# A change to a kernel

A Trainium2 kernel in raw Bass. Each change is traced through the code before it is run; then its result is given, and at the end why.

## The inputs

From the reference program:

~~~python
D_MODEL = 1024
BATCH = 1
SEQ = 512
DEPTH = 2
GRID_W = 64
CTX_LEN = 256
EPS = 1e-6
N_MOD = 6
HY_WIDTH = 512
HY_ORDER = 2
HY_BANDS = 16
HY_EMB = 1 + 2 * HY_BANDS
HY_FFN = 64
SHORT_K = 3
HY_FAST_DECAY = 0.3
HY_SLOW_DECAY = 1.5
HY_TARGET = 1e-2
MLA_HEADS = 8
QK_NOPE = 64
QK_ROPE = 32
V_DIM = 64
Q_LORA = 384
KV_LORA = 256
ROPE_PAIRS = QK_ROPE // 4
ROPE_BASE = 10000.0
ATTN_SCALE = (QK_NOPE + QK_ROPE) ** -0.5
Q_BLOCK = 128
N_GROUPS = 8
EXP_PER_GROUP = 8
N_EXPERTS = N_GROUPS * EXP_PER_GROUP
TOP_K = 2
D_EXPERT = 256
MOE_BLOCK = 128
HY_COLS = (HY_ORDER + 1) * HY_WIDTH
MLA_END = HY_COLS + Q_LORA + KV_LORA + QK_ROPE
IN_COLS = MLA_END + 2 * D_MODEL
kernel_name = "hyena_mla_hier_moe_dit_trunk"
~~~

The reference program's inputs, by name, type and shape:

~~~text
x: float32 [1, 512, 1024]
c: float32 [1, 1024]
ctx: float32 [1, 256, 1024]
c_ctx: float32 [1024]
w_ada: float32 [2, 1024, 6144]
b_ada: float32 [2, 6144]
norm1_g: float32 [2, 1024]
w_in: float32 [2, 1024, 4256]
q_norm_g: float32 [2, 384]
kv_norm_g: float32 [2, 256]
w_uq: float32 [2, 384, 768]
w_ukv: float32 [2, 256, 1024]
sc_w: float32 [2, 3, 1536]
sc_b: float32 [2, 1536]
flt_w1: float32 [2, 33, 64]
flt_b1: float32 [2, 64]
flt_freq: float32 [2, 64]
flt_w2: float32 [2, 64, 64]
flt_b2: float32 [2, 64]
flt_w3: float32 [2, 64, 2048]
flt_bias: float32 [2, 2, 512]
w_hy_o: float32 [2, 512, 1024]
w_mla_o: float32 [2, 512, 1024]
w_out: float32 [2, 1024, 1024]
norm2_g: float32 [2, 1024]
w_router_g: float32 [2, 1024, 8]
b_router_g: float32 [2, 8]
w_router_e: float32 [2, 1024, 64]
b_router_e: float32 [2, 64]
w_gate_e: float32 [2, 64, 1024, 256]
w_up_e: float32 [2, 64, 1024, 256]
w_down_e: float32 [2, 64, 256, 1024]
final_g: float32 [1024]
~~~

## The kernel

This version passes the check below. Parts that the changes do not touch are left out, as marked.

~~~python
import itertools
import math
from contextlib import ExitStack, contextmanager
import concourse.bass as bass
from concourse import mybir
import numpy as np
F32 = mybir.dt.float32
I32 = mybir.dt.int32
ACT = mybir.ActivationFunctionType
ALU = mybir.AluOpType
AX = mybir.AxisListType
P = 128
D = 1024
KC = D // P
SEQ, CTX = 512, 256
TOK = SEQ + CTX
XT, CT = SEQ // P, CTX // P
TT = TOK // P
DEPTH = 2
EPS = 1e-6
N_MOD = 6
# ... lines 22 to 38 left out
NE = NG * EG
DE = 256
SLOTS = 64
# ... lines 42 to 56 left out
def layout_constants():
# ... lines 58 to 63 left out
        part = np.arange(n // step)
# ... lines 65 to 83 left out
    pos = np.stack([r.reshape(-1), col.reshape(-1)], axis=-1).astype(f)
# ... lines 85 to 95 left out
    iota = np.zeros((P, 102), f)
# ... lines 97 to 105 left out
def stage(nc, name, signals, buffers=()):
    with ExitStack() as ctx:
        mine = {n: ctx.enter_context(nc.sbuf_tensor(f"{name}_{n}", shape, dt[0] if dt else F32))
                for n, shape, *dt in buffers}
        sems = {n: nc.alloc_semaphore(f"{name}_{n}") for n in signals}
# ... lines 111 to 142 left out
def prepare_stage(nc, m, a, consts, dram, rows_l, rows_g):
# ... lines 144 to 151 left out
    for _, _, t, _ in items:
# ... lines 153 to 165 left out
    sems = ["c_in", "rows_in", "small_in", "w3_in", "decay0_in", "decay1_in", "dft0_in", "dft1_in", "sil_zeroed", "c_turned", "rows_turned", "cols_kept", "sil_done",
# ... lines 167 to 176 left out
    with stage(nc, "prep", sems, bufs) as (block, s):
        loaded, h_out = [s[f"ada{k}_in"] for k in range(RING)], [s["h0_out"], s["h1_out"]]
        taps_of, f, out, ss, rn = s["g"], s["f"], s["out"], s["ss"], s["rn"]
# ... lines 180 to 187 left out
        def _(sp):
# ... lines 189 to 211 left out
            for t in range(TT):
                src = a["x"][0, t * P:(t + 1) * P] if t < XT else a["ctx"][0, (t - XT) * P:(t - XT + 1) * P]
                sp.dma_start(m.resid[:, t], src).then_inc(m.tokens_in, 16)
        @block.tensor
        def _(pe):
# ... lines 217 to 281 left out
            nc.tensor.transpose(m.ps[:, 3, 0:RG_ALL], s["table"][0:RG_ALL, DEPTH], m.ident[0:RG_ALL, 0:RG_ALL]).then_inc(s["c_turned"], 1)
# ... lines 283 to 339 left out
        def _(act):
            def squares(k):
                for g in range(NF):
                    e, q = divmod(g, HC)
                    act.wait_ge(s["f_done"], NF * k + g + 1)
                    if NF * k + g >= 2:
                        act.wait_ge(s["sq_done"], NF * k + g - 1)
                    nc.scalar.activation(s["sq"][:, g % 2, 0:lengths[k]], taps_of[:, k % 2, e, q, 0:lengths[k]], ACT.Square,
                                         accum_out=ss[:, k % 2, g:g + 1]).then_inc(s["sq_done"], 1)
            def root(k):
                act.wait_ge(s["var_done"], k + 1)
                nc.scalar.activation(rn[:, k % 2], s["var"][:], ACT.Sqrt).then_inc(s["root_done"], 1)
# ... lines 352 to 380 left out
            act.dma_start(m.ident[:], consts["ident"]).then_inc(s["c_in"], 16)
# ... lines 382 to 430 left out
        def _(pool):
            for unit, (k, j) in enumerate(units):
# ... lines 433 to 436 left out
                pool.dma_start(dram["h"][l][t][o, :, :, j], out[:, unit % 2]).then_inc(h_out[unit % 2], 16)
# ... lines 438 to 440 left out
        def _(dve):
# ... lines 442 to 453 left out
            def inverse_norm(k):
                r = rn[:, k % 2]
                dve.wait_ge(s["sq_done"], NF * (k + 1))
                nc.vector.memset(taps_of[:, k % 2, 1, :, 0:1], 0.0)
                nc.vector.tensor_scalar_add(s["var"][:], ss[:, k % 2], EPS).then_inc(s["var_done"], 1)
# ... lines 459 to 579 left out
def mod_row(dram, l, t, part):
    return dram["mod"][l, t, part].partition_broadcast(P)
def gain_row(dram, l, t, k):
    return dram["gain"][l, t, k].partition_broadcast(P)
def first_norm_stage(nc, m, dram, prefetch):
    streams = spans(True)
    work = [(t, at // P + j) for t, at, n in streams for j in range(n // P)]
    NT = len(work)
    sems = ["sq_done", "chain", "root_done", "diag_done", "tr_done", "evac_a", "evac_v", "mod_turned", "mod_kept"]
# ... lines 589 to 591 left out
    with stage(nc, "norm1", sems, bufs) as (block, s):
        @block.sync
        def _(sp):
            sp.wait_ge(s["mod_kept"], 1)
            for l in range(DEPTH):
                sp.dma_start(dram["mod"][l].rearrange("t m (c p) -> (t m c) p", p=P), s["mod"][:, l]).then_inc(m.mod_rows, 16)
            sp.dma_start(dram["gain"].rearrange("l t k (c p) -> (l t k c) p", p=P), s["mod"][0:4 * DEPTH * KC, 2]).then_inc(m.mod_rows, 16)
            prefetch(sp)
        @block.scalar
        def _(act):
            def square(j):
                t, tile = work[j]
                act.wait_ge(m.tokens_in, 16 * TT)
                if j >= 1:
                    act.wait_ge(s["sq_done"], j)
                nc.scalar.activation(s["sq"][:], m.resid[:, tile], ACT.Square, accum_out=s["ss"][:, j:j + 1]).then_inc(s["sq_done"], 1)
            def root(j):
                act.wait_ge(s["chain"], 5 * j + 1)
                nc.scalar.activation(s["r"][:, j:j + 1], s["var"][:, j:j + 1], ACT.Sqrt).then_inc(s["root_done"], 1)
            def keep(t, at, n, past):
                for c in range(0, KC, 2):
                    act.wait_ge(s["tr_done"], past)
                    nc.scalar.activation(m.u[:, c, at:at + n], m.ps[:, c, 0:n], ACT.Identity, scale=m.gain[:, 0, t, 0, c:c + 1],
                                         bias=m.mod[:, 0, t, c:c + 1]).then_inc(s["evac_a"], 1)
# ... lines 616 to 627 left out
        def _(pe):
            for l in range(DEPTH):
                nc.tensor.transpose(m.ps[0:2 * N_MOD * KC, 7, l * P:(l + 1) * P], m.mod[:, l].rearrange("p t n -> p (t n)"), m.ident[:])
            nc.tensor.transpose(m.ps[0:4 * DEPTH * KC, 7, 2 * P:3 * P], m.gain.rearrange("p l t k c -> p (l t k c)"),
                                m.ident[:]).then_inc(s["mod_turned"], 1)
# ... lines 633 to 644 left out
        def _(dve):
            link = Chain(dve, s["chain"])
            def scale(j):
                r, var, tmp = (s[name][:, j:j + 1] for name in ("r", "var", "tmp"))
                dve.wait_ge(s["sq_done"], j + 1)
                link(nc.vector.tensor_scalar(var, s["ss"][:, j:j + 1], 1.0 / D, EPS, ALU.mult, ALU.add))
                dve.wait_ge(s["root_done"], j + 1)
                refined_rsqrt(nc, link, r, var, tmp)
                if j >= 2:
                    dve.wait_ge(s["tr_done"], j - 1)
                nc.vector.tensor_scalar_mul(s["diag"][:, j % 2], m.ident[:], r).then_inc(s["diag_done"], 1)
            def keep(t, at, n, past):
                for c in range(1, KC, 2):
                    dve.wait_ge(s["tr_done"], past)
                    nc.vector.tensor_scalar(m.u[:, c, at:at + n], m.ps[:, c, 0:n], m.gain[:, 0, t, 0, c:c + 1], m.mod[:, 0, t, c:c + 1],
                                            ALU.mult, ALU.add).then_inc(s["evac_v"], 1)
            for j in range(2, NT + 2):
                scale(j - 2)
                if j - 1 in ended:
                    keep(*ended[j - 1], j - 1)
BLEND_SIGNALS = ["g_in", *(f"y{j}_in" for j in range(TT)), "weights_spread", "sum_done", "gain_done", "added", "sq_done", "chain", "root_done", "scaled",
                 "tr_done", "evac_a", "evac_v", "out_done", "out_stored"]
ACT_CHUNKS = 4
def blend(nc, m, l, a, dram, s, homes, streams, out):
    work = [(t, at // P + j) for t, at, n in streams for j in range(n // P)]
    NT = len(work)
    final = out is not None
# ... lines 672 to 685 stand in the diff
        sp.wait_ge(s["late_done"], 1)
        for j, (t, tile) in enumerate(work):
            for k in range(2):
                at = k * TOK + tile * P
                sp.dma_start(y[j][:, k], dram["y"][at:at + P]).then_inc(s[f"y{j}_in"], 16)
        if final:
            for j in range(NT):
                sp.wait_ge(s["out_done"], j + 1)
                sp.dma_start(out[0, j * P:(j + 1) * P], homes["o"][:, j]).then_inc(s["out_stored"], 16)
            sp.wait_ge(s["out_stored"], 16 * NT)
    def gpsimd(pool):
# ... lines 697 to 712 stand in the diff
            if j >= 2:
                pe.wait_ge(s["evac_a"], j - 1)
                pe.wait_ge(s["evac_v"], j - 1)
# ... lines 716 to 721 stand in the diff
            if j >= 2 and not final:
# ... lines 723 to 732 stand in the diff
        def scale(j):
            act.wait_ge(s["chain"], 5 * j + 5)
            if j >= 2:
                act.wait_ge(s["tr_done"], j - 1)
            nc.scalar.mul(scaled[:, j % 2], m.resid[:, work[j][1]], r[:, j:j + 1]).then_inc(s["scaled"], 1)
        def keep(j):
            t, tile = work[j]
            act.wait_ge(s["tr_done"], j + 1)
            for c in range(ACT_CHUNKS):
                last = nc.scalar.activation(homes["u"][:, c, tile * P:(tile + 1) * P], m.ps[:, 4 + 2 * (j % 2) + c // 4, (c % 4) * P:(c % 4 + 1) * P],
# ... lines 743 to 756 stand in the diff
        def variance(j):
            dve.wait_ge(s["sq_done"], j + 1)
            link(nc.vector.tensor_scalar(var[:, j:j + 1], ss[:, j:j + 1], 1.0 / D, EPS, ALU.mult, ALU.add))
        def refine(j):
            dve.wait_ge(s["root_done"], j + 1)
            refined_rsqrt(nc, link, r[:, j:j + 1], var[:, j:j + 1], tmp[:, j:j + 1])
        def gate(j):
            dve.wait_ge(s["sum_done"], j + 1)
            if j >= 2:
                dve.wait_ge(s["added"], j - 1)
            nc.vector.tensor_tensor(gated[:, j % 2], m.ps[:, 2 * (j % 2):2 * (j % 2) + 2].rearrange("p b n -> p (b n)"), g[:, work[j][0]],
                                    ALU.mult).then_inc(s["gain_done"], 1)
        def add(j):
            dve.wait_ge(s["gain_done"], j + 1)
            resid = m.resid[:, work[j][1]]
            nc.vector.tensor_tensor(resid, resid, gated[:, j % 2], ALU.add).then_inc(s["added"], 1)
        def keep(j):
            t, tile = work[j]
            dve.wait_ge(s["tr_done"], j + 1)
            for c in range(ACT_CHUNKS, KC):
                last = nc.vector.tensor_scalar(homes["u"][:, c, tile * P:(tile + 1) * P], m.ps[:, 4 + 2 * (j % 2) + c // 4, (c % 4) * P:(c % 4 + 1) * P],
# ... lines 778 to 785 stand in the diff
            if j < NT:
                gate(j)
            if 1 <= j <= NT:
# ... lines 789 to 799 stand in the diff
    def run(sp):
        sp.dma_start(w[:, g % 2], w_in[l].rearrange("(c p) n -> p c n", p=P)[:, :, g * HW:(g + 1) * HW]).then_inc(loaded[g % 2], 16)
    return run
def hyena_in_stage(nc, m, l, w_in, streams, early, then):
    n_tok = sum(n for _, _, n in streams)
    tiles = n_tok // P
    NT = 3 * HC
    NP = NT // 2
    H, KH = n_tok // 2, KC // 2
# ... lines 809 to 811 left out
    with stage(nc, f"hyin{l}", ["t1_done", "t2_done", "t3_done", "t4_done", "s1_done", "s2_done", "s3_done", "s4_done",
# ... lines 813 to 817 left out
        s1, s2, s4 = (s["s"][:, k] for k in range(3))
# ... lines 819 to 835 left out
        def _(pool):
            for i in range(NP):
# ... lines 838 to 840 left out
                nc.gpsimd.tensor_tensor(s1, a21, a22, ALU.add).then_inc(s["s1_done"], 1)
                pool.wait_ge(s["s1_done"], i + 1)
                before(pool, "p6_done", i)
                nc.gpsimd.tensor_tensor(s2, s1, a11, ALU.subtract).then_inc(s["s2_done"], 1)
# ... lines 845 to 849 left out
        def _(pe):
# ... lines 851 to 865 left out
            for i in range(NP):
# ... lines 867 to 886 left out
                product(B5, s1, t1).then_inc(s["p5_done"], 1)
# ... lines 888 to 897 left out
        def _(act):
# ... lines 899 to 908 left out
            def middle(k):
# ... lines 910 to 912 left out
                nc.scalar.activation(dst[:, 0:n_tok], s["c"][:, (k // 2) % 2, k % 2], ACT.Identity,
                                     scale=col(R_SCW + NT, k), bias=col(R_SCB, k)).then_inc(s["mid_done"], 1)
# ... lines 915 to 1003 left out
def conv_stage(nc, m, l, streams, consts, dram, early, w_in, latent):
# ... lines 1005 to 1009 left out
    sems = ["dft1_in", "idft0_in", "idft1_in", "h1_in", "fwd_done", "other_done", "z_done", "z_joined", "products_done", "u_done", "sine_done", "dve", "y_done", "inv_done", "evac",
            "latent_done", "raw_done", "wkr_in", "swapped"]
    late = [o == 1 and order0[t, half] == i - 2 for i, (t, _, _, o, half) in enumerate(jobs)]
# ... lines 1013 to 1019 left out
    with stage(nc, f"conv{l}", sems, bufs) as (block, s):
# ... lines 1021 to 1033 left out
        def _(pe):
            def forward(i):
                t, at, n, o, half = jobs[i]
# ... lines 1037 to 1040 left out
                if o:
                    pe.wait_ge(s["evac"], order0[t, half] + 1)
# ... lines 1043 to 1057 left out
            def inverse(i):
                t, at, n, o, half = jobs[i]
# ... lines 1060 to 1153 left out
        def _(dve):
            link = Chain(dve, s["dve"])
            def unfold(i):
                t, at, n, o, half = jobs[i]
# ... lines 1158 to 1171 left out
            def products(i):
                t, at, n, o, half = jobs[i]
# ... lines 1174 to 1193 left out
            def sums(i):
                t, at, n, o, half = jobs[i]
# ... lines 1196 to 1223 left out
            def gate(i):
                t, at, n, o, half = jobs[i]
                dve.wait_ge(s["inv_done"], i + 1)
                b = 4
                if o == 0:
                    x = m.x1[:, at // P:(at + n) // P, half * HALF:(half + 1) * HALF]
                    got = m.ps[:, b:b + n // P // 2].rearrange("p b (q c) -> p (b q) c", q=2)
                    nc.vector.tensor_tensor(x, got, x, ALU.mult).then_inc(s["evac"], 1)
# ... lines 1232 to 1248 left out
def qkv_stage(nc, m, l, w_in, w_ukv, consts, streams_q, latent, values, then):
# ... lines 1250 to 1254 left out
    with stage(nc, f"qkv{l}", ["rope_in", "turned", "sq_done",
                               "sum_done", "dve", "root_done", "diag_done", "rows_done", "norm_done", "key_zeroed"],
               [("sq", [P, QC + KVC, TOK]), ("r", [P, sum(tiles_of)]), ("var", [P, sum(tiles_of)]), ("tmp", [P, sum(tiles_of)]),
                ("diag", [P, sum(tiles_of), P]), ("t", [P, 2, SEQ]), ("g", [P, QC])]) as (block, s):
# ... lines 1259 to 1280 left out
                        last = nc.tensor.matmul(m.ps[:, 4 + k, j:j + 1], s["sq"][:, c, j * P:(j + 1) * P], m.ones[:, 0:1],
                                                start=c == first, stop=c == past - 1)
# ... lines 1283 to 1295 left out
        def _(act):
            nc.scalar.mul(s["g"][:], m.cols[:, l, R_QG:R_QG + QC], SCALE)
            def root(turn, k):
                act.wait_ge(s["dve"], 5 * turn + 1)
                part = slice(k * NQ, k * NQ + tiles_of[k])
                nc.scalar.activation(s["r"][:, part], s["var"][:, part], ACT.Sqrt).then_inc(s["root_done"], 1)
# ... lines 1302 to 1346 left out
def attention_stage(nc, m, l, a, streams_q, early, values_w, then):
# ... lines 1348 to 1370 left out
    with stage(nc, f"attn{l}", ["swapped", "key_copied", "v_done", "v_evac", "proj_done", "rot_done", "proj_act", "rotated",
# ... lines 1372 to 1512 left out
        def _(act):
# ... lines 1514 to 1529 left out
            def exponential(u):
# ... lines 1531 to 1534 left out
                nc.scalar.activation(s["p"][:, u % 4, 0:nk], scores_of(u), ACT.Exp, bias=s["nm"][:, u % 2:u % 2 + 1],
                                     accum_out=s["sum"][:, u % 4:u % 4 + 1]).then_inc(s["exp_done"], 1)
# ... lines 1537 to 1554 left out
        def _(dve):
# ... lines 1556 to 1582 left out
            def output(g):
                i, at, k0, nk, past = groups[g]
                dve.wait_ge(s["pv_done"], g + 1)
                nc.vector.tensor_copy(m.ya[:, i, at:at + GQ], m.ps[:, 6, 0:GQ]).then_inc(s["o_done"], 1)
# ... lines 1587 to 1610 left out
def merge_stage(nc, m, l, a, streams, early, then):
    n_tok = sum(n for _, _, n in streams)
# ... lines 1613 to 1617 left out
    with stage(nc, f"merge{l}", ["t1_done", "t2_done", "t3_done", "t4_done", "s1_done", "s2_done", "s3_done", "s4_done",
# ... lines 1619 to 1623 left out
        def blocks(c):
            a11, a12, a21, a22 = (w[:, c % 2, k * KH:(k + 1) * KH] for k in range(4))
            s1, s2, s4 = (s["s"][:, c % 2, k] for k in range(3))
# ... lines 1627 to 1637 left out
        def _(pool):
            def weight_sums(c):
                a11, a12, a21, a22, s1, s2, s3, s4 = blocks(c)
# ... lines 1641 to 1658 left out
        def _(pe):
# ... lines 1660 to 1663 left out
            def gate_products(c):
                a11, a12, a21, a22, s1, s2, s3, s4 = blocks(c)
# ... lines 1666 to 1679 left out
                product(Z, s1, t1).then_inc(s["p5_done"], 1)
# ... lines 1681 to 1773 left out
def out_stage(nc, m, l, dram, streams, early, picks, then):
    work = [(t, at // P + j) for t, at, n in streams for j in range(n // P)]
    NT = len(work)
# ... lines 1777 to 1779 left out
    with stage(nc, f"out{l}", ["g_in", "mm_done", "prod_done", "added", "sq_done", "chain", "root_done", "gained", "utok_done", "tr_done", "ut_done",
# ... lines 1781 to 1785 left out
        def _(sp):
            sp.wait_ge(m.mod_rows, 16 * (DEPTH + 1))
            for t, _, _ in streams:
                for k, src in enumerate((mod_row(dram, l, t, 2), gain_row(dram, l, t, 1), mod_row(dram, l, t, 3))):
                    sp.dma_start(s["g"][:, t, k], src).then_inc(s["g_in"], 16)
            then(sp)
            for j, (t, tile) in enumerate(work):
                sp.wait_ge(s["utok_done"], j + 1)
                sp.dma_start(dram["u"][tile * P:(tile + 1) * P], s["utok"][:, j % 2]).then_inc(u_out[j % 2], 16)
# ... lines 1795 to 1797 left out
        def _(pe):
# ... lines 1799 to 1813 left out
            for j, (t, tile) in enumerate(work):
                if j >= 2:
                    pe.wait_ge(s["prod_done"], j - 1)
                for half in range(2):
                    if j == 0:
                        pe.wait_ge(loaded[half], 16)
# ... lines 1820 to 1827 left out
        def _(act):
            for j, (t, tile) in enumerate(work):
                act.wait_ge(s["added"], j + 1)
                if j >= 1:
                    act.wait_ge(s["sq_done"], j)
                nc.scalar.activation(s["t"][:], m.resid[:, tile], ACT.Square, accum_out=s["ss"][:, j:j + 1]).then_inc(s["sq_done"], 1)
# ... lines 1834 to 1840 left out
        def _(dve):
# ... lines 1842 to 1845 left out
            dve.wait_ge(s["g_in"], 48 * len(streams))
            for j, (t, tile) in enumerate(work):
# ... lines 1848 to 1851 left out
                nc.vector.tensor_tensor(m.resid[:, tile], m.resid[:, tile], s["t"][:], ALU.add).then_inc(s["added"], 1)
                dve.wait_ge(s["sq_done"], j + 1)
                link(nc.vector.tensor_scalar(var, s["ss"][:, j:j + 1], 1.0 / D, EPS, ALU.mult, ALU.add))
# ... lines 1855 to 1860 left out
                nc.vector.scalar_tensor_tensor(u, m.resid[:, tile], r, s["g"][:, t, 1], ALU.mult, ALU.mult).then_inc(s["gained"], 1)
# ... lines 1862 to 1868 left out
def chip_memory(nc, ctx):
    def sb(name, shape, dtype=F32):
        return ctx.enter_context(nc.sbuf_tensor(name, shape, dtype))
    m = Memory()
    m.resid = sb("resid", [P, TT, D])
    m.tokens_in, m.mod_rows = nc.alloc_semaphore("tokens_in"), nc.alloc_semaphore("mod_rows")
    m.ident = sb("ident", [P, P])
    m.ones = sb("ones", [P, P])
    m.cols = sb("cols", [P, DEPTH, R_ALL])
    m.mod = sb("mod", [P, DEPTH, 2, N_MOD * KC])
# ... lines 1879 to 1882 left out
    m.ps = ctx.enter_context(nc.psum_tensor("ps", [P, 8, 512], F32))
    return m
def mixers(nc, m, l, a, consts, dram, late, begun):
    last = l == DEPTH - 1
    streams = spans(not last)
    def buffer(scope, name, shape):
        return scope.enter_context(nc.sbuf_tensor(f"{name}{l}", shape, F32))
    def signals(name, n):
        return [nc.alloc_semaphore(f"{name}{l}_{k}") for k in range(n)]
# ... lines 1892 to 1919 left out
        m.ya = buffer(whole, "ya", [P, HC, TOK])
# ... lines 1921 to 1952 left out
A_ALL = 2 * TOK
# ... lines 1954 to 1956 left out
IOTA_COLS = 102
ROUTER_LOADS = 6
def router_loads(sp, l, a, consts, picks):
# ... lines 1960 to 1963 left out
    sp.dma_start(picks["bias"][:, 0:NG], a["b_router_g"][l].partition_broadcast(P)).then_inc(loaded, 16)
    sp.dma_start(picks["bias"][:, NG:R], a["b_router_e"][l].partition_broadcast(P)).then_inc(loaded, 16)
    sp.dma_start(picks["triu"][:], consts["triu"]).then_inc(loaded, 16)
    sp.dma_start(picks["iota"][:], consts["iota"]).then_inc(loaded, 16)
def router_stage(nc, m, l, streams, picks, then):
    n_tok = sum(n for _, _, n in streams)
    NT = n_tok // P
    R = NG + NE
    LOW = -3.0e38
    sel, pos, cnt, iota = picks["sel"], picks["pos"], picks["cnt"], picks["iota"]
    bias, triu, lg = picks["bias"], picks["triu"], picks["lg"]
    sems = ["dve",
# ... lines 1976 to 1981 left out
    with stage(nc, f"route{l}", sems, bufs) as (block, s):
# ... lines 1983 to 1987 left out
            nc.tensor.matmul(m.ps[:, 6, 0:NT * NE], m.ones[:], s["before"][:, 0:NT].rearrange("p t e -> p (t e)"), start=False, stop=True)
            last = nc.tensor.matmul(m.ps[:, 7, 0:NE], m.ones[:], s["before"][:, NT], start=True, stop=True)
# ... lines 1990 to 2042 left out
            link(nc.vector.tensor_tensor(s["before"][:, 1], s["before"][:, 0], s["both"][:, 0], ALU.add))
            for j in range(1, NT):
                last = nc.vector.tensor_tensor(s["before"][:, j + 1], s["before"][:, j], s["both"][:, j], ALU.add)
# ... lines 2046 to 2070 left out
            link(nc.vector.tensor_scalar(s["late"][:], listed, -float(TOK), -float(TOK), ALU.is_ge, ALU.mult))
            nc.vector.scalar_tensor_tensor(m.rows[0:SLOTS, 0:NE], listed, float(NO_ROW), s["late"][:], ALU.add, ALU.add)
# ... lines 2073 to 2096 left out
def strided_transposes(nc, ps, src, n, ident):
    for c in range(n):
        last = nc.tensor.transpose(ps[:, c * SLOTS:(c + 1) * SLOTS], src.rearrange("p (q c) -> p c q", c=n)[:, c], ident[0:SLOTS, 0:SLOTS])
# ... lines 2100 to 2107 left out
    load_down(eng, a, l, e, w, down_sem)
def moe_stage(nc, m, l, a, dram, ring, homes, streams, picks, out):
    slots, gu_in, down_in = ring
    wgu, wd = [gate_up_part(w) for w in slots], [down_part(w) for w in slots]
    n_tok = sum(n for _, _, n in streams)
# ... lines 2113 to 2126 stand in the diff
        h, sg = s["gated"][0:SLOTS], s["gated"]
        scratch = s["rows_out"][:].rearrange("p b n -> p (b n)")
        big = scratch[:, 0:2 * NT * NE].rearrange("p (k t e) -> p k t e", k=2, t=NT)
        cmp = scratch[:, 0:NOV * NE].rearrange("p (o e) -> p o e", o=NOV)
        def wait(eng, sem, n):
# ... lines 2132 to 2145 left out
        @block.sync
        def _(sp):
            def next_gate_up(j, b):
                wait(sp, s["gu_done"], j - (RU - 1))
                load_gate_up(sp, a, l, j, slots[b], gu_in[b])
# ... lines 2151 to 2156 stand in the diff
                    next_gate_up(i * RU + b, b % RU)
                    next_down(i * RU + b - 1, b - 1)
            for j in range(NE // RU * RU + 1, NE):
                next_gate_up(j, j % RU)
                next_down(j - 1, (j - 1) % RU)
            next_down(NE - 1, (NE - 1) % RU)
            joined.early_loads(sp)
            late.sync(sp)
            joined.sync(sp)
        @block.gpsimd
        def _(pool):
            def gather(j):
                if j < GR:
                    nc.gpsimd.memset(xg[:, j], 0.0).then_inc(s["zeroed"], 1)
                    pool.wait_ge(s["zeroed"], j + 1)
                else:
                    pool.wait_ge(s["xt_done"], j - (GR - 1))
# ... lines 2174 to 2176 left out
            def scatter(j):
                pool.wait_ge(s["ya"], j + 1)
                pool.wait_ge(s["yb"], j + 1)
# ... lines 2180 to 2190 left out
        def _(pe):
            def x_transposes(j, b, r):
# ... lines 2193 to 2195 left out
                strided_transposes(nc, m.ps[:, 2 + b % 2], xg[:, b % GR], KC, m.ident).then_inc(s["xt_done"], 1)
            def down(j, b, landed):
                wait(pe, down_in[b], landed)
                wait(pe, s["ht_evac"], j + 1)
                wait(pe, s["ya"], j - 1)
                wait(pe, s["yb"], j - 1)
                down_both(nc, m.ps[:, 5 + b % 2], ht[:, b % 2], wd[b]).then_inc(s["down_done"], 1)
            def body(j, b, r):
# ... lines 2204 to 2206 left out
                gate_up(nc, m.ps[:, b % 2], xt[:, b % 2], wgu[b]).then_inc(s["gu_done"], 1)
# ... lines 2208 to 2212 left out
                wait(pe, s["ht_evac"], j)
                pe.sem_inc(s["turns"], 1)
                strided_transposes(nc, m.ps[:, 4], h[:, b % 2], 2, m.ident).then_inc(s["ht_done"], 1)
            def late_lists():
                pe.wait_ge(s["late_slots"], 1)
                for k in range(2):
                    for j in range(NT):
                        last = nc.tensor.matmul(m.ps[0:SLOTS, 7, 0:NOV], s["slot"][:, k, j], s["tag"][:, k, j],
                                                start=k == 0 and j == 0, stop=k == 1 and j == NT - 1)
                last.then_inc(s["late_table"], 1)
# ... lines 2223 to 2228 stand in the diff
            def run(j, b):
                wait(eng, s["down_done"], j + 1)
                if inner(j):
                    eng.wait_ge(scattered[b % 2], (j - (b % 2)) * 8)
                else:
                    wait(eng, scattered[b % 2], 16 * (j // 2))
                copy(y[:, b % 2, half * 512:(half + 1) * 512], m.ps[half * SLOTS:(half + 1) * SLOTS, 5 + b % 2]).then_inc(sem, 1)
            return run
        @block.scalar
# ... lines 2238 to 2244 stand in the diff
                copy(xt[:, b % 2], m.ps[:, 2 + b % 2].rearrange("p (c q) -> p c q", c=KC)).then_inc(s["x_evac"], 1)
            def body(j, b, r):
                wait(act, s["gu_done"], j + 1)
                wait(act, s["h_done"], j - 1)
                nc.scalar.activation(sg[SLOTS:2 * SLOTS, b % 2], m.ps[0:SLOTS, b % 2, 0:DE], ACT.Silu).then_inc(s["silu_done"], 1)
                if inner(j) or j + 1 < NE:
                    x_copy(j + 1, b + 1)
                if inner(j) or j >= 1:
                    y_half(j - 1, (b - 1) % RU)
            x_copy(0, 0)
            rounds(act, body)
            y_half(NE - 1, (NE - 1) % RU)
            late.scalar(act)
# ... lines 2258 to 2264 stand in the diff
                nc.vector.tensor_tensor(h[:, b % 2], m.ps[SLOTS:2 * SLOTS, b % 2, 0:DE], sg[SLOTS:2 * SLOTS, b % 2],
                                        ALU.mult).then_inc(s["h_done"], 1)
                if inner(j) or j >= 1:
                    y_half(j - 1, (b - 1) % RU)
                wait(dve, s["ht_done"], j + 1)
                wait(dve, s["down_done"], j - 1)
                nc.vector.tensor_copy(ht[:, b % 2], m.ps[:, 4, 0:2 * SLOTS].rearrange("p (c q) -> p c q", c=2)).then_inc(s["ht_evac"], 1)
            def over(ap, *shape):
                return ap.broadcast_to([P, *shape])
            def late_slots():
                link = Chain(dve, s["dve"])
                link(nc.vector.tensor_scalar(s["late_base"][:], cnt[:], 1.0 / SLOTS, -0.5 - 0.5 / SLOTS, ALU.mult, ALU.add))
# ... lines 2277 to 2300 left out
                link(nc.vector.tensor_tensor(cmp, over(s["incl"][:, None, :], NOV, NE),
                                             over(iota[:, 64:64 + NOV][:, :, None], NOV, NE), ALU.is_le))
# ... lines 2303 to 2306 left out
            def late_lists():
                link = Chain(dve, s["dve"], LATE_LINKS)
                listed = m.ps[0:SLOTS, 7, 0:NOV]
                dve.wait_ge(s["late_table"], 1)
                link(nc.vector.tensor_scalar(s["late"][:], listed, -float(TOK), -float(TOK), ALU.is_ge, ALU.mult))
# ... lines 2312 to 2317 stand in the diff
            joined.vector(dve)
LATE_LINKS = 19
# ... lines 2320 to 2326 stand in the diff
    xg, xt, h, sg, ht, y = s["xg"][:, 0], s["xt"][:, 0], s["gated"][0:SLOTS, 0], s["gated"][:, 0], s["ht"][:, 0], s["rows_out"][0:SLOTS, 0]
    row, idx = m.rows[0:SLOTS, 0:1], m.table[0:SLOTS, 0:1]
    lanes = Memory()
    def blocks(eng, n, body):
# ... lines 2331 to 2344 left out
    def gpsimd(pool, scattered):
        def body(i):
# ... lines 2347 to 2350 left out
            pool.wait_ge(s["late_y"], i + 1)
# ... lines 2352 to 2361 left out
        pool.sem_inc(s["late_done"], 1)
    def tensor(pe):
        def body(i):
            pe.wait_ge(s["late_g_in"], i * 16 + 16)
            pe.sem_inc(s["turns"], 1)
            strided_transposes(nc, m.ps[:, 0], xg, KC, m.ident).then_inc(s["late_pe"], 1)
# ... lines 2368 to 2372 left out
            strided_transposes(nc, m.ps[:, 2], h, 2, m.ident).then_inc(s["late_pe"], 1)
# ... lines 2374 to 2376 left out
    def scalar(act):
        def body(i):
            act.wait_ge(s["late_pe"], i * 4 + 6)
            nc.scalar.activation(sg[SLOTS:2 * SLOTS], m.ps[0:SLOTS, 1, 0:DE], ACT.Silu).then_inc(s["late_silu"], 1)
        blocks(act, count(act), body)
    def vector(dve):
        def body(i):
            dve.wait_ge(s["late_block"], i + 1)
            nc.vector.tensor_scalar(row, m.rows[0:SLOTS, bass.ds(i + NE, 1)], 0.0, None, ALU.add)
            nc.vector.tensor_scalar(idx, m.table[0:SLOTS, bass.ds(i + NE, 1)], 0.0, None, ALU.add).then_inc(s["late_idx"], 1)
            dve.wait_ge(s["late_pe"], i * 4 + 5)
            nc.vector.tensor_copy(xt, m.ps[:, 0].rearrange("p (c q) -> p c q", c=KC)).then_inc(s["late_x"], 1)
            dve.wait_ge(s["late_silu"], i + 1)
            nc.vector.tensor_tensor(h, m.ps[SLOTS:2 * SLOTS, 1, 0:DE], sg[SLOTS:2 * SLOTS], ALU.mult).then_inc(s["late_h"], 1)
# ... lines 2391 to 2398 stand in the diff
EARLY_EXPERTS = 3
def blend_homes(nc, l, slot_at, base, top, final):
    def at(name, shape, offset):
        return nc.alloc_sbuf_tensor_at(f"{name}{l}", shape, F32, offset=offset)
    row = 4 * D
    y0, y2, y5 = at("y0_", [P, 2, 2, D], slot_at[4]), at("y2_", [P, 3, 2, D], slot_at[1]), at("y5_", [P, 2, D], slot_at[2])
    homes = {"y": [y0[:, 0], y0[:, 1], y2[:, 0], y2[:, 1], y2[:, 2], y5[:]],
             "g": at("blend_g", [P, 2, D], slot_at[2] + 2 * row), "spread": at("spread", [P, TT, 2, P], slot_at[2] + 4 * row),
             "gated": at("blend_gated", [P, 2, D], slot_at[3]), "scaled": at("blend_scaled", [P, 2, D], slot_at[3] + 2 * row),
             "sq": at("blend_sq", [P, D], slot_at[3] + 4 * row)}
    small = at("blend_small", [P, 4, 8], slot_at[3] + 5 * row)
    homes.update({name: small[:, k] for k, name in enumerate(("ss", "var", "tmp", "r"))})
    if final:
        homes["fg"], homes["o"] = at("final_fg", [P, D], slot_at[2]), at("final_o", [P, XT, D], slot_at[0])
    else:
        homes["u"], homes["w_hy"] = at("next_u", [P, KC, TOK], base), at("next_w_hy", [P, 2, KC, HW], top - 2 * KC * HW * 4)
        homes["w_hy_in"] = [nc.alloc_semaphore(f"w_hy_in{l + 1}_{k}") for k in range(2)]
    return homes
def experts(nc, m, l, a, consts, dram, late, out_early, out):
    streams = spans(l < DEPTH - 1)
    n_tok = sum(n for _, _, n in streams)
    with ExitStack() as whole:
# ... lines 2421 to 2430 left out
        def first_round(sp, of):
            for b in of:
                load_expert(sp, a, l, b, slots[b], gu_in[b], down_in[b])
        for b in range(EARLY_EXPERTS):
# ... lines 2435 to 2441 stand in the diff
                picks[name] = until_moe.enter_context(nc.sbuf_tensor(f"pick_{name}{l}", shape, F32))
            def out_prefetch(sp):
                router_loads(sp, l, a, consts, picks)
                first_round(sp, range(EARLY_EXPERTS))
            out_stage(nc, m, l, dram, streams, out_early, picks, out_prefetch)
            late.close()
# ... lines 2448 to 2451 left out
        homes = blend_homes(nc, l, slot_at, base, top, out is not None)
        moe_stage(nc, m, l, a, dram, (slots, gu_in, down_in), homes, streams, picks, out)
    return None if out is not None else {"at": (base, top), **{name: homes[name] for name in ("u", "w_hy", "w_hy_in")}}
def trunk(nc, a, consts, out):
    ended_signals.clear()
    with ExitStack() as ctx:
        m = chip_memory(nc, ctx)
        dram = {"u": nc.dram_tensor("rows_in", [TOK, D], F32).ap(), "y": nc.dram_tensor("rows_out", [A_ALL, D], F32).ap(),
                "mod": nc.dram_tensor("mod_rows", [DEPTH, 2, N_MOD, D], F32).ap(), "gain": nc.dram_tensor("gain_rows", [DEPTH, 2, 2, D], F32).ap(),
                "h": [[nc.dram_tensor(f"transfer{l}_{t}", [2, P, 2, (SEQ, CTX)[t] // P // 2, 2, HW], F32).ap() for t in range(2)]
# ... lines 2462 to 2488 left out
~~~

## The check

Each version is built for the chip and then run in the instruction-level simulator with its race detector on. The run must end, and the outputs must be finite and agree with the reference within bounds. A version can fail by a data race, a semaphore race, a deadlock, NaN or inf, wrong values, a read of memory that it has not written, or a refusal by the build. The simulator fills memory that was never written with NaN and refuses most reads of bytes that still belong to an earlier tile.

## Change 1, to the kernel above

~~~diff
--- before.py
+++ after.py
@@ -672,14 +672,17 @@
     y, g, spread, ss, var, tmp, r = (homes[name] for name in ("y", "g", "spread", "ss", "var", "tmp", "r"))
     gated, scaled, sq = homes["gated"], homes["scaled"], homes["sq"]
     lanes = Memory()
+    def total(j):
+        return m.ps[:, 2 * j:2 * j + 2].rearrange("p b n -> p (b n)") if final else m.resid[:, work[j][1]]
     def early_loads(sp):
         if not final:
             sp.wait_ge(s["down_done"], NE - RU + 2)
             for k in range(2):
                 hyena_in_loads(a["w_in"], l + 1, (homes["w_hy"], homes["w_hy_in"]), k)(sp)
         sp.wait_ge(s["down_done"], NE - 1)
-        for t, _, _ in streams:
-            sp.dma_start(g[:, t], mod_row(dram, l, t, 5)).then_inc(s["g_in"], 16)
+        if not final:
+            for t, _, _ in streams:
+                sp.dma_start(g[:, t], mod_row(dram, l, t, 5)).then_inc(s["g_in"], 16)
         if final:
             sp.dma_start(homes["fg"][:], a["final_g"].partition_broadcast(P)).then_inc(s["g_in"], 16)
     def sync(sp):
@@ -697,16 +700,24 @@
         for j, (t, tile) in enumerate(work):
             for k in range(2):
                 nc.gpsimd.tensor_scalar(spread[:, j, k], m.ident[:], m.weight[:, k, tile:tile + 1], None, ALU.mult).then_inc(s["weights_spread"], 1)
+    def residual(pe, j):
+        for half in range(2):
+            nc.tensor.matmul(m.ps[:, 2 * j + half], m.ident[:], m.resid[:, work[j][1], half * 512:(half + 1) * 512], start=True, stop=False)
+    def upper_residuals(pe):
+        pe.wait_ge(s["yb"], NE)
+        pe.wait_ge(s["ht_evac"], NE)
+        for j in range(NT // 2, NT):
+            residual(pe, j)
     def tensor(pe):
         def sums(j):
             pe.wait_ge(s["weights_spread"], 2 * j + 2)
             pe.wait_ge(s[f"y{j}_in"], 32)
-            if j >= 2:
+            if j >= 2 and not final:
                 pe.wait_ge(s["gain_done"], j - 1)
             for half in range(2):
                 for k in range(2):
-                    last = nc.tensor.matmul(m.ps[:, 2 * (j % 2) + half], spread[:, j, k], y[j][:, k, half * 512:(half + 1) * 512],
-                                            start=k == 0, stop=k == 1)
+                    last = nc.tensor.matmul(m.ps[:, 2 * (j if final else j % 2) + half], spread[:, j, k], y[j][:, k, half * 512:(half + 1) * 512],
+                                            start=k == 0 and not final, stop=k == 1)
             last.then_inc(s["sum_done"], 1)
         def turn(j):
             pe.wait_ge(s["scaled"], j + 1)
@@ -716,6 +727,10 @@
             for c in range(KC):
                 last = nc.tensor.transpose(m.ps[:, 4 + 2 * (j % 2) + c // 4, (c % 4) * P:(c % 4 + 1) * P], scaled[:, j % 2, c * P:(c + 1) * P], m.ident[:])
             last.then_inc(s["tr_done"], 1)
+        if final:
+            pe.wait_ge(s["late_done"], 1)
+            for j in range(NT // 2):
+                residual(pe, j)
         for j in range(NT + 2):
             if j < NT:
                 sums(j)
@@ -723,10 +738,13 @@
                 turn(j - 2)
     def scalar(act):
         def square(j):
-            act.wait_ge(s["added"], j + 1)
+            if final:
+                act.wait_ge(s["sum_done"], j + 1)
+            else:
+                act.wait_ge(s["added"], j + 1)
             if j >= 1:
                 act.wait_ge(s["sq_done"], j)
-            nc.scalar.activation(sq[:], m.resid[:, work[j][1]], ACT.Square, accum_out=ss[:, j:j + 1]).then_inc(s["sq_done"], 1)
+            nc.scalar.activation(sq[:], total(j), ACT.Square, accum_out=ss[:, j:j + 1]).then_inc(s["sq_done"], 1)
         def root(j):
             act.wait_ge(s["chain"], 5 * j + 1)
             nc.scalar.activation(r[:, j:j + 1], var[:, j:j + 1], ACT.Sqrt).then_inc(s["root_done"], 1)
@@ -743,14 +761,18 @@
                                             ACT.Identity, scale=m.gain[:, l + 1, t, 0, c:c + 1], bias=m.mod[:, l + 1, t, c:c + 1])
             last.then_inc(s["evac_a"], 1)
         nc.scalar.activation(tmp[:, 0:1], m.ones[:, 0:1], ACT.Sqrt)
+        if final:
+            for j in range(NT):
+                square(j)
+                root(j)
+            return
         for j in range(NT + 2):
             if 1 <= j <= NT:
                 root(j - 1)
-                if not final:
-                    scale(j - 1)
+                scale(j - 1)
             if j < NT:
                 square(j)
-            if j >= 2 and not final:
+            if j >= 2:
                 keep(j - 2)
     def vector(dve):
         link = Chain(dve, s["chain"])
@@ -778,8 +800,15 @@
                                                m.gain[:, l + 1, t, 0, c:c + 1], m.mod[:, l + 1, t, c:c + 1], ALU.mult, ALU.add)
             last.then_inc(s["evac_v"], 1)
         def output(j):
-            nc.vector.scalar_tensor_tensor(homes["o"][:, j], m.resid[:, work[j][1]], r[:, j:j + 1], homes["fg"][:], ALU.mult, ALU.mult).then_inc(s["out_done"], 1)
-        dve.wait_ge(s["g_in"], 16 * (len(streams) + final))
+            nc.vector.scalar_tensor_tensor(homes["o"][:, j], total(j), r[:, j:j + 1], homes["fg"][:], ALU.mult, ALU.mult).then_inc(s["out_done"], 1)
+        if final:
+            dve.wait_ge(s["g_in"], 16)
+            for j in range(NT):
+                variance(j)
+                refine(j)
+                output(j)
+            return
+        dve.wait_ge(s["g_in"], 16 * len(streams))
         for j in range(NT + 2):
             if 1 <= j <= NT:
                 variance(j - 1)
@@ -789,11 +818,10 @@
                 refine(j - 1)
             if j < NT:
                 add(j)
-            if 1 <= j <= NT and final:
-                output(j - 1)
-            if j >= 2 and not final:
+            if j >= 2:
                 keep(j - 2)
     lanes.early_loads, lanes.sync, lanes.gpsimd, lanes.tensor, lanes.scalar, lanes.vector = early_loads, sync, gpsimd, tensor, scalar, vector
+    lanes.upper_residuals = upper_residuals
     return lanes
 def hyena_in_loads(w_in, l, early, g):
     w, loaded = early
@@ -2113,14 +2141,15 @@
     NT = n_tok // P
     NOV = overflow_blocks(n_tok)
     sel, pos, cnt, iota = picks["sel"], picks["pos"], picks["cnt"], picks["iota"]
-    sems = ["g0", "g1", "g2", "s0", "s1", "zeroed", "gu_done", "xt_done", "ht_done", "down_done",
+    gated_rows = out is not None
+    sems = ["g0", "g1", "g2", "s0", "s1", "row_gate_in", "zeroed", "gu_done", "xt_done", "ht_done", "down_done",
             "silu_done", "x_evac", "ya", "h_done", "ht_evac", "yb", "turns", "dve", "late_slots", "late_table", *LATE_SIGNALS, *BLEND_SIGNALS]
     bufs = [("slot", [P, 2, NT, SLOTS]), ("tag", [P, 2, NT, NOV]), ("late_base", [P, NE]), ("incl", [P, NE]),
             ("q", [P, 2, NT]), ("ob", [P, 2, NT]), ("at", [P, 2, NT]), ("oe", [P, NOV]),
             ("late", [SLOTS, NOV]), ("xg", [SLOTS, GR, D]), ("xt", [P, 2, KC, SLOTS]), ("gated", [P, 2, DE]), ("ht", [P, 2, 2, SLOTS]),
-            ("rows_out", [P, 2, D])]
+            ("rows_out", [P, 2, D])] + ([("row_gate", [P, 512])] if gated_rows else [])
     with stage(nc, f"moe{l}", sems, bufs) as (block, s):
-        late = late_experts(nc, m, l, a, dram, s, ring, n_tok)
+        late = late_experts(nc, m, l, a, dram, s, ring, n_tok, gated_rows)
         joined = blend(nc, m, l, a, dram, s, homes, streams, out)
         gathered, scattered = [s["g0"], s["g1"], s["g2"]], [s["s0"], s["s1"]]
         xg, xt, ht, y = s["xg"], s["xt"], s["ht"], s["rows_out"][0:SLOTS]
@@ -2151,6 +2180,10 @@
             def next_down(j, b):
                 wait(sp, s["down_done"], j - (RU - 1))
                 load_down(sp, a, l, j, slots[b], down_in[b])
+            if gated_rows:
+                for half in range(2):
+                    sp.dma_start(s["row_gate"][half * SLOTS:(half + 1) * SLOTS],
+                                 dram["mod"][l, 0, 5, half * 512:(half + 1) * 512].partition_broadcast(SLOTS)).then_inc(s["row_gate_in"], 16)
             next_gate_up(RU, 0)
             with sp.Fori(1, NE // RU) as i:
                 for b in range(1, RU + 1):
@@ -2223,6 +2256,8 @@
             x_transposes(0, 0, 0)
             rounds(pe, body, late_lists)
             down(NE - 1, (NE - 1) % RU, (NE - 1) // RU * 16 + 16)
+            if gated_rows:
+                joined.upper_residuals(pe)
             late.tensor(pe)
             joined.tensor(pe)
         def copy_y(eng, sem, copy, half):
@@ -2238,7 +2273,7 @@
         def _(act):
             def copy(out, in_):
                 return nc.scalar.activation(out, in_, ACT.Copy)
-            y_half = copy_y(act, s["ya"], copy, 0)
+            y_half = (lambda j, b: None) if gated_rows else copy_y(act, s["ya"], copy, 0)
             def x_copy(j, b):
                 wait(act, s["xt_done"], j + 1)
                 wait(act, s["gu_done"], j - 1)
@@ -2258,7 +2293,15 @@
             joined.scalar(act)
         @block.vector
         def _(dve):
-            y_half = copy_y(dve, s["yb"], nc.vector.tensor_copy, 1)
+            def gated(half):
+                return lambda out, in_: nc.vector.tensor_tensor(out, in_, s["row_gate"][half * SLOTS:(half + 1) * SLOTS], ALU.mult)
+            if gated_rows:
+                first_half, second_half = copy_y(dve, s["ya"], gated(0), 0), copy_y(dve, s["yb"], gated(1), 1)
+                def y_half(j, b):
+                    first_half(j, b)
+                    second_half(j, b)
+            else:
+                y_half = copy_y(dve, s["yb"], nc.vector.tensor_copy, 1)
             def body(j, b, r):
                 wait(dve, s["silu_done"], j + 1)
                 wait(dve, s["ht_done"], j - 1)
@@ -2312,6 +2355,8 @@
                 nc.vector.scalar_tensor_tensor(m.rows[0:SLOTS, NE:NE + NOV], listed, float(NO_ROW), s["late"][:], ALU.add, ALU.add)
                 nc.vector.tensor_scalar_add(m.table[0:SLOTS, NE:NE + NOV], listed, float(NO_ROW))
             late_slots()
+            if gated_rows:
+                dve.wait_ge(s["row_gate_in"], 32)
             rounds(dve, body, late_lists)
             y_half(NE - 1, (NE - 1) % RU)
             late.vector(dve)
@@ -2320,7 +2365,7 @@
 LATE_LINKS = 19
 LATE_SIGNALS = ["late_w_in", "late_idx", "late_g_in", "late_sc_out", "late_pe", "late_x", "late_silu", "late_h", "late_ht", "late_y", "late_block",
                 "late_done"]
-def late_experts(nc, m, l, a, dram, s, ring, n_tok):
+def late_experts(nc, m, l, a, dram, s, ring, n_tok, gated_rows):
     NOV = overflow_blocks(n_tok)
     w = ring[0][0]
     wgu, wd = gate_up_part(w), down_part(w)
@@ -2391,8 +2436,13 @@
             dve.wait_ge(s["late_pe"], i * 4 + 7)
             nc.vector.tensor_copy(ht, m.ps[:, 2, 0:2 * SLOTS].rearrange("p (c q) -> p c q", c=2)).then_inc(s["late_ht"], 1)
             dve.wait_ge(s["late_pe"], i * 4 + 8)
-            nc.vector.tensor_copy(y[:, 0:512], m.ps[0:SLOTS, 3])
-            nc.vector.tensor_copy(y[:, 512:D], m.ps[SLOTS:2 * SLOTS, 3]).then_inc(s["late_y"], 1)
+            for half in range(2):
+                part, got = y[:, half * 512:(half + 1) * 512], m.ps[half * SLOTS:(half + 1) * SLOTS, 3]
+                if gated_rows:
+                    last = nc.vector.tensor_tensor(part, got, s["row_gate"][half * SLOTS:(half + 1) * SLOTS], ALU.mult)
+                else:
+                    last = nc.vector.tensor_copy(part, got)
+            last.then_inc(s["late_y"], 1)
         blocks(dve, count(dve), body)
     lanes.sync, lanes.gpsimd, lanes.tensor, lanes.scalar, lanes.vector = sync, gpsimd, tensor, scalar, vector
     return lanes
@@ -2435,7 +2485,7 @@
             ring_buffer(b, "left")
         m.rows = whole.enter_context(nc.sbuf_tensor(f"rows{l}", [P, NE + overflow_blocks(TOK)], I32))
         picks = {name: whole.enter_context(nc.sbuf_tensor(f"pick_{name}{l}", shape, F32))
-                 for name, shape in (("sel", [P, 2, TT, NE]), ("pos", [P, 2, TT]), ("cnt", [P, NE]), ("iota", [P, IOTA_COLS]))}
+                 for name, shape in (("sel", [P, 2, n_tok // P, NE]), ("pos", [P, 2, TT]), ("cnt", [P, NE]), ("iota", [P, IOTA_COLS]))}
         picks["router_in"] = nc.alloc_semaphore(f"router_in{l}")
         with ExitStack() as until_moe:
             for name, shape in (("wr", [P, KC, NG + NE]), ("bias", [P, NG + NE]), ("triu", [P, P]), ("lg", [P, n_tok // P, NG + NE])):
~~~

### Trace

1. Hunks in order.
   - blend: `total(j)` is PSUM banks 2j and 2j+1 when final. The gate load into `g` is dropped when final. `residual` and `upper_residuals` are new PE matmuls. `sums` uses banks 2j, 2j+1 with start=False. PE waits for `late_done`, then runs residuals 0 and 1.
   - blend scalar: `square` waits `sum_done` and reads PSUM; the final loop is square, root. Vector: the final loop is variance, refine, output, after `g_in` 16.
   - moe_stage: new semaphore `row_gate_in`, new buffer `row_gate` [128, 512], two loads on SP, and `upper_residuals` before `late.tensor`.
   - moe_stage scalar: `y_half` becomes a no-op when `gated_rows`. Vector does both halves, multiplied by `row_gate`, incrementing `ya` and `yb`.
   - late_experts: its y is gated too. `pick_sel` takes n_tok // P tiles.

2. Algebra. The old result was resid + g·Σ w·y; the new one multiplies each y row by g before the weighted sum. Final streams hold only x, so NT = 4 and t = 0, and `dram["mod"][l, 0, 5, ...]` is the same row as `mod_row(dram, l, 0, 5)`. Both regular and late rows are gated, once each. `row_gate` partitions 0-63 hold columns 0-511 and 64-127 hold columns 512-1023, matching `m.ps[half * SLOTS:...]`. Values agree.

3. Operand legality of the gated copy. Half 1 reads PSUM 64-127 and SBUF 64-127 and writes SBUF 0-63. One PSUM tensor input per VectorE instruction is allowed by the Trainium skill's PSUM page, and there is only one SBUF tensor input, so differing SBUF quadrants do not arise. Output is fp32 in SBUF. Legal.

4. Is `row_gate` written before use? Two DMAs add 16 each, and DVE waits for 32 before `rounds`, which is the full count. The DRAM row was written in norm1, and SP waited `m.mod_rows` at 16 * (DEPTH + 1) in out_stage. Ordered.

5. Accumulation in PSUM. `residual(j)` uses start=True on banks 2j and 2j+1 over all 128 partitions, and `sums(j)` follows with start=False twice per bank. For j = 2, 3 the banks are 4 to 7, issued before `late.tensor`. Late work uses bank 0 (transposes), 1 (gate and up), 2 (h transposes) and 3 (down). It never starts a group in banks 4 to 7, so the written bits survive. Residuals for j = 0, 1 come after `late_done` and cover banks 0 to 3.

6. Are banks 4 to 7 free for `upper_residuals`? Bank 4's last reader is the `ht_evac` copy, waited at NE. Banks 5 and 6 are read by DVE with `yb` waited at NE; `ya`'s read sits before it on the strict-FIFO DVE queue. Bank 7 is read by `late_lists` on DVE inside `rounds`, earlier than the last `yb`. Closed.

7. Are banks 0 to 3 free for the lower residuals? `ht_evac` at NE follows h(63), which follows silu(63). The last x copy was needed by gate_up(63). With late blocks, Pool waits `late_y` before `late_done`. Closed by those waits.

8. Readers of the totals. For j = 0: PE increments `sum_done` to 1, ACT squares banks 0-1, DVE variance waits `sq_done` 1, ACT root waits `chain` 1, DVE refine waits `root_done` 1, then output reads banks 0-1. For j = 3: `chain` 16, banks 6-7. ACT and DVE never hold one pair together, and PE is already past it. Five chain links per j match 5j+1. `g_in` reaches 16 with the single fg load.

9. The ya/yb move. PE `down` waits `ya` and `yb` at j-1; Pool scatter waits both at j+1. All increments now come from DVE. DVE y_half(j-1) needs `down_done` j, as it already did for half 1, so no new cycle arises. `scattered` waits are repeated for each half. No deadlock appears.

10. Which waits left ACT with its y_half? `copy_y` did `wait(eng, s["down_done"], j + 1)`, then a scatter wait. The tail call `y_half(NE - 1, ...)` made ACT wait for `down_done` 64. That is now a lambda returning None. What does ACT touch next? After `late.scalar(act)` comes `joined.scalar(act)`, whose first instruction is `nc.scalar.activation(tmp[:, 0:1], m.ones[:, 0:1], ACT.Sqrt)`, with no wait of its own.

11. Where is `tmp`? `small = at("blend_small", [P, 4, 8], slot_at[3] + 5 * row)` with row = 4096. `tmp` is entry 2, so it starts at slot 3 + 20480 + 64 = 20544. An expert's weights take 8·512·4 = 16384 bytes for gate and up and 2·1024·4 = 8192 for down, 24576 in all, so offset 20544 lies inside the slot. Slot indices reach 4; for RU = 5 or 6, 63 % RU = 3. Slot 3 therefore holds expert 63, the last. With down weights after gate and up, byte 20544 belongs to `wd[3]`, which `down(NE - 1, ...)` reads and `load_down` writes.

12. Does another wait order this write? ACT's body(63) waits `gu_done` 64 and `h_done` 62, issues silu(63), and skips x_copy. PE's down(63) needs `ht_evac` 64, which needs h(63), which needs this silu. So down(63) starts after ACT's last main-loop instruction, and ACT is free to run ahead. `late.scalar` is `blocks(act, count(act), body)`; its body waits `late_pe`, which follows down(63) on PE, but only if an overflow block exists. With 512 tokens, top 2, 64 experts and 64 slots, the mean load is 16, so zero blocks is plausible. `count` and `blocks` are left out; a wait inside them past down(63) is not shown. `late_slots` is signalled before the last round.

13. Other engines on slot 3. DVE's `var` writes come after `sum_done`, and ACT's `sq` write also waits `sum_done`. Only the table-warming write to `tmp` is exposed. It may land before or during down(63), and may also meet the load of those weights.

14. Space. `row_gate` adds 2048 bytes and `pick_sel` gives back 2·2·64·4 = 1024, so growth is small. Late y gating reads `row_gate` after its DVE wait.

15. Weighing. PSUM reuse, accumulation, gating and counts close. The write of `tmp[:, 0:1]` into expert 63's slot lost its only visible guard, `down_done` 64. The forecast is an unordered access between ACT and PE in SBUF, with doubt resting on the hidden `count`/`blocks` lines and the part order inside a slot.

Verdict before the run: it fails with a data race (chance of passing: 30 in 100).

### Result

The version failed with a data race.

~~~text
RaceCondition: Single-core race (core 0)
WRITE(blend_small1_13161) without proper synchronization with prior op WRITE(w1_3) that updates expert_down1_3 to 176, but this WRITE only waited on expert_down1_3 >= 160 since its last clear or decrement (148 increments before that are not counted). The prior op is SDMA packets on HWDGE queue of SP (qSPDynamicHW) engines 0,1,2,3,4,5,6,7,8,9,10,11,12,13,14,15 (#605 on engine 0).
Prior Instruction I-13293 :  SP DMACopy wait:S[moe1_down_done]>=58 out=[dt.float32@w1_3_set+4096:[[6144, 128], [1, 2048]]] in=[dt.float32@in_w_down_e_set+33292288:[[2048, 128], [1, 2048]]] queue=qSPDynamicHW mode=Copy oob_is_err=True cce_op=AluOpType.bypass single_packet=False ant_dge_precooked=True  update:S[expert_down1_3]+=16
Current Instruction I-14989 : ACT Activation out=[dt.float32@blend_small1_13161_set+16:[[32, 128], [1, 1]]] in=[dt.float32@ones_set:[[128, 128], [1, 1]], 0, 1, 0] func=ActivationFunctionType.Sqrt 
~~~

## Trying a fix

Steps 10 to 12 found it: ACT I-14989 writes `tmp` in `blend_small1`, inside `w1_3`. The value 176 is expert 63's down load, I-13293; ACT had waited only for 160. A `down_done` wait at `NE` must come before that write, ordering it behind both the load and `down(63)`.

~~~diff
--- before.py
+++ after.py
@@ -761,4 +761,6 @@
                                             ACT.Identity, scale=m.gain[:, l + 1, t, 0, c:c + 1], bias=m.mod[:, l + 1, t, c:c + 1])
             last.then_inc(s["evac_a"], 1)
+        if final:
+            act.wait_ge(s["down_done"], NE)
         nc.scalar.activation(tmp[:, 0:1], m.ones[:, 0:1], ACT.Sqrt)
         if final:
~~~

`down(63)` waits for `expert_down1_3` at 176 before its matmuls raise `down_done` to 64, so ACT's write now follows both the load and the reads. PE raises `down_done` before it needs anything from ACT's blend part, so no cycle arises, and `early_loads` already waits on the same absolute count. No space is added. The remaining risk is a second fault that the first hid, in the PSUM totals or the late blocks, whose left-out waits stay unseen. Chance of passing: 87 in 100.

The patched version passed the check.

The run confirms that the fault is gone and that no second one shows in the simulator; the patched version was not run on a chip. The patch cures it, giving up the overlap of ACT's `Sqrt` warm-up with the last down product. One slip in the forecast: `early_loads` "already waits on the same absolute count" is false if it means `NE`, since its printed waits are for `NE - RU + 2` and `NE - 1` on that semaphore.

## Why change 1 failed

The rule comes from the message and the code: with no barrier or drain between, a compute engine's write into reused bytes needs a wait chain from their last load and their last reader. Before the change, ACT's tail call of `y_half` supplied both.

A chip would be exposed too. Nothing in the reported order holds ACT back, and a write landing between load and product replaces a weight in every partition. No run shows how often that would happen.

The trace in hindsight. The verdict before the run was right, and steps 10 to 12 decided it. Step 11 left RU at "5 or 6" and the order of weights inside a slot open; the load's wait for 58, which is 63 - (RU - 1), gives RU = 6, and its offset of 4096 elements puts the down weights after gate and up. Step 12 rested on the left-out `count` and `blocks`; the message shows that they supply no sufficient order. The trace centred on the PE read and also named the load, which is the pair reported. The simulator pass of the patched version found nothing against the PSUM reuse of steps 5 to 8.

To carry over. When work moves off an engine, list the waits that leave with it and check that engine's later accesses which those waits ordered, even a table-warming dummy write, against the buffers overlaid at their addresses.
